# A change to a kernel

A Trainium2 kernel in Tile for eight cores. Each change is traced through the code before it is run; then its result is given, and at the end why.

## The inputs

From the reference program:

~~~python
D_MODEL = 1024
BATCH = 1
SEQ = 1024
DEPTH = 1
GRID_W = 64
D_MIX = D_MODEL
D_ATTN = D_MIX // 2
D_FOUR = D_MIX - D_ATTN
N_HEADS_A = 8
HEAD_DIM = D_ATTN // N_HEADS_A
WIN_H = 8
WIN_W = 16
N_FOUR_GROUPS = 8
FOUR_GROUP_DIM = D_FOUR // N_FOUR_GROUPS
D_PROJ = 3 * D_ATTN + D_FOUR
N_EXPERT_GROUPS = 4
EXPERTS_PER_GROUP = 8
N_EXPERTS = N_EXPERT_GROUPS * EXPERTS_PER_GROUP
TOP_K_FINE = 2
D_EXPERT = D_MODEL // 4
RMS_EPS = 1e-6
kernel_name = "hymba_natten_fnet_hiermoe_encoder"
_drawn_inputs = setup_float32
def setup_float32(seed: int = 0) -> dict:
    key = jax.random.key(0)
    ks = jax.random.split(key, 18)
    f32 = jnp.float32
    nrm = lambda k, shape, s: jax.random.normal(k, shape, f32) * s
    gain = lambda k, shape: 1.0 + 0.05 * jax.random.normal(k, shape, f32)
    return {
        "x": jax.random.normal(ks[0], (BATCH, SEQ, D_MODEL), f32),
        "norm_mix": gain(ks[1], (DEPTH, D_MODEL)),
        "w_in": nrm(ks[2], (DEPTH, D_MODEL, D_PROJ), D_MODEL ** -0.5),
        "rpb": nrm(ks[3], (DEPTH, N_HEADS_A, 2 * WIN_H - 1, 2 * WIN_W - 1), 0.5),
        "w_four": nrm(ks[4], (DEPTH, N_FOUR_GROUPS, FOUR_GROUP_DIM, FOUR_GROUP_DIM), FOUR_GROUP_DIM ** -0.5),
        "b_four": nrm(ks[5], (DEPTH, D_FOUR), 0.02),
        "g_attn_out": gain(ks[6], (DEPTH, D_ATTN)),
        "g_four_out": gain(ks[7], (DEPTH, D_FOUR)),
        "w_out": nrm(ks[8], (DEPTH, D_MIX, D_MODEL), D_MIX ** -0.5),
        "norm_moe": gain(ks[9], (DEPTH, D_MODEL)),
        "w_router_coarse": nrm(ks[10], (DEPTH, D_MODEL, N_EXPERT_GROUPS), D_MODEL ** -0.5),
        "b_router_coarse": nrm(ks[11], (DEPTH, N_EXPERT_GROUPS), 0.01),
        "w_router_fine": nrm(ks[12], (DEPTH, D_MODEL, N_EXPERTS), D_MODEL ** -0.5),
        "b_router_fine": nrm(ks[13], (DEPTH, N_EXPERTS), 0.01),
        "w_gate": nrm(ks[14], (DEPTH, N_EXPERTS, D_MODEL, D_EXPERT), D_MODEL ** -0.5),
        "w_up": nrm(ks[15], (DEPTH, N_EXPERTS, D_MODEL, D_EXPERT), D_MODEL ** -0.5),
        "w_down": nrm(ks[16], (DEPTH, N_EXPERTS, D_EXPERT, D_MODEL), D_EXPERT ** -0.5),
        "norm_final": gain(ks[17], (D_MODEL,)),
    }
def setup_float32(seed=0):
    import zlib
    import numpy as np
    out = dict(_drawn_inputs(seed))
    spreads = {}
    factors = {'b_router_coarse': 13.188, 'b_router_fine': 4.128}
    for name, (base, spread) in spreads.items():
        noise = np.random.default_rng([zlib.crc32(name.encode()), seed]).standard_normal(out[name].shape)
        drawn = base * np.exp(spread * noise) if base else spread * noise
        out[name] = __import__('jax').numpy.asarray(drawn.astype(out[name].dtype))
    for name, factor in factors.items():
        out[name] = (out[name] * factor).astype(out[name].dtype)
    return out
def setup_inputs():
    return {k: jnp.asarray(v).astype(jnp.bfloat16) for k, v in setup_float32(0).items()}
~~~

## The kernel

This version passes the check below.

~~~python
import contextlib
import numpy as np
import ml_dtypes
import concourse.bass as bass
import concourse.tile as tile
from concourse import mybir
F32 = mybir.dt.float32
BF = mybir.dt.bfloat16
U32 = mybir.dt.uint32
OP = mybir.AluOpType
AF = mybir.ActivationFunctionType
AX = mybir.AxisListType
CORES = ("core_a", "core_b", "hbm")
GROUPS = [list(range(8))]
EPS = 1e-6
NEG = -1.0e30
def input_shard_spec():
    return {
        "rpb": (None, CORES, None, None),
        "w_four": (None, CORES, None, None),
        "b_four": (None, CORES),
        "w_gate": (None, CORES, None, None),
        "w_up": (None, CORES, None, None),
        "w_down": (None, CORES, None, None),
    }
def _consts():
    bf = ml_dtypes.bfloat16
    p = np.arange(128)
    ident = np.eye(128)
    flip = np.zeros((128, 128))
    for h in range(2):
        for i in range(64):
            flip[64 * h + i, 64 * h + 63 - i] = 1.0
    upper = (p[:, None] < p[None, :]).astype(float)
    ones = np.ones((128, 128))
    slots = np.tile(np.arange(1, 129)[None, :], (128, 1))
    q = 63 - (p % 64)
    cs = np.clip(q - 8, 0, 48)
    kc = np.arange(64)
    mask = np.where((kc[None] >= cs[:, None]) & (kc[None] < cs[:, None] + 16), 0.0, NEG)
    c = np.arange(64)
    ang = 2 * np.pi * ((c[:, None] * c[None]) % 64) / 64
    ch = np.zeros((128, 128))
    ch[:64, :64] = np.cos(ang) / 8
    ch[:64, 64:] = np.sin(ang) / 8
    alt = np.zeros((128, 1024))
    alt[0] = np.where(np.arange(1024) % 2 == 0, 1.0, -1.0) / 32
    alt[1] = 1.0
    tw = np.zeros((128, 8, 4, 7))
    tw[..., 0] = p[:, None, None]
    tw[..., 1] = 128.0 * np.arange(8)[None, :, None] - 4096.0
    tw[..., 4] = 1.0
    early = np.concatenate([ident, ones, flip, mask, ch], axis=1).astype(bf)
    late = np.concatenate([alt, upper, slots, tw.reshape(128, -1)], axis=1).astype(bf)
    t = np.arange(512)
    k = np.arange(513)
    ang = 2 * np.pi * ((t[:, None] * k[None]) % 1024) / 1024
    dft = np.stack([np.cos(ang) / 32, -np.sin(ang) / 32])
    dft = dft.reshape(2, 4, 128, 513).transpose(2, 0, 1, 3).reshape(128, -1).astype(bf)
    io = np.zeros((128, 2), np.float32)
    io[:, 0] = p
    io[:, 1] = -p
    return early, late, dft, io
def kernel(tc, ins, outs):
    nc = tc.nc
    early_np, late_np, dft_np, io_np = _consts()
    cd = [nc.inline_tensor(a, name=n) for a, n in
          ((early_np, "early"), (late_np, "late"), (dft_np, "dft"), (io_np, "iotas"))]
    E = mybir.EngineType
    with contextlib.ExitStack() as st:
        st.enter_context(tc.manual_schedule(engines={E.PE, E.DVE, E.Activation, E.SP}))
        _body(tc, nc, ins, outs[0], st, cd)
def _body(tc, nc, ins, out, st, cd):
    V, S, G, T, SY = nc.vector, nc.scalar, nc.gpsimd, nc.tensor, nc.sync
    early_d, late_d, dft_d, io_d = cd
    sb = st.enter_context(tc.tile_pool(name="sb", bufs=1))
    wk = st.enter_context(tc.tile_pool(name="wk", bufs=2))
    ps = st.enter_context(tc.tile_pool(name="ps", bufs=5, space=bass.MemoryType.PSUM))
    pt = st.enter_context(tc.tile_pool(name="pt", bufs=3, space=bass.MemoryType.PSUM))
    dr = st.enter_context(tc.tile_pool(name="dr", bufs=1, space=bass.MemoryType.DRAM))
    def mm():
        return ps.tile([128, 512], F32, name="mm", tag="mm")
    def tp():
        return pt.tile([128, 1024], BF, name="tp", tag="tp")
    def after(ins_, dep):
        tc.add_manual_dep(ins_.ins, dep.ins.name,
                          mybir.DependencyInfo(mybir.DependencyClass.Sync, mybir.DependencyReason.DATA),
                          reason="paced load")
    early = sb.tile([128, early_d.shape[1]], BF, name="earlyt")
    xa = sb.tile([128, 8, 1024], BF, name="xa", tag="xa")
    wi = sb.tile([128, 8, 4, 64], BF, name="wi")
    gmix = sb.tile([128, 8], BF, name="gmix")
    x2 = ins["x"][0]
    def load_x(q, i):
        q.dma_start(out=xa[:, i, :], in_=x2[i * 128 : (i + 1) * 128, :])
    S.dma_start(out=early[:], in_=early_d[:, :])
    load_x(SY, 0)
    S.dma_start(out=gmix[:], in_=ins["norm_mix"][0, :].rearrange("(p k) -> p k", k=8))
    load_x(SY, 1)
    load_x(S, 2)
    load_x(SY, 3)
    pid = SY.partition_id()
    for b in range(4):
        SY.dma_start(
            out=wi[:, :, b, :],
            in_=ins["w_in"][0, :, bass.ds(pid * 64 + b * 512, 64)].rearrange("(p k) c -> p k c", k=8),
        )
    for i in range(4, 8):
        load_x(SY, i)
    ident, ones, flip = early[:, 0:128], early[:, 128:256], early[:, 256:384]
    mask, chd = early[:, 384:448], early[:, 448:576]
    half = sb.tile([128, 8], F32, name="half")
    G.memset(half[:], -0.5)
    rp = sb.tile([15, 160], BF, name="rp")
    G.memset(rp[:], 0.0)
    G.dma_start(out=rp[:, 64:95], in_=ins["rpb"][0, 0])
    rp_d = dr.tile([15, 160], BF, name="rp_d")
    G.dma_start(out=rp_d[:, :], in_=rp[:])
    bt = sb.tile([128, 15, 64], BF, name="bt")
    full = rp_d[:, :]
    toep = bass.AP(tensor=full.tensor, offset=full.offset + 16, ap=[[1, 64], [160, 15], [1, 64]])
    wf = sb.tile([64, 64], BF, name="wf")
    G.dma_start(out=wf[:], in_=ins["w_four"][0, 0])
    ab2 = sb.tile([2, 64], BF, name="ab2")
    G.dma_start(out=ab2[1:2, :], in_=ins["b_four"][:, :])
    G.dma_start(out=bt[0:64], in_=toep)
    G.dma_start(out=bt[64:128], in_=toep)
    dft = sb.tile([128, 2, 4, 1024], BF, name="dftt", tag="dftt")
    SY.dma_start(out=dft[:, :, :, 0:513].rearrange("p a i k -> p (a i) k"),
                 in_=dft_d[:, :].rearrange("p (i k) -> p i k", k=513))
    late = sb.tile([128, late_d.shape[1]], BF, name="latet")
    SY.dma_start(out=late[:], in_=late_d[:, :])
    ga = sb.tile([128, 2, 4], BF, name="ga")
    SY.dma_start(out=ga[:, 0, :], in_=ins["g_attn_out"][0, :].rearrange("(p k) -> p k", k=4))
    SY.dma_start(out=ga[:, 1, :], in_=ins["g_four_out"][0, :].rearrange("(p k) -> p k", k=4))
    wo = sb.tile([128, 2, 4, 1024], BF, name="wo")
    for a in (1, 0):
        SY.dma_start(out=wo[:, a], in_=ins["w_out"][0, a * 512 : a * 512 + 512, :].rearrange("(p k) d -> p k d", k=4))
    alt, upper, slots = late[:, 0:1024], late[:, 1024:1152], late[:, 1152:1280]
    tw = late[:, 1280:1504].rearrange("p (r e c) -> p r e c", r=8, e=4)
    xo = sb.tile([128, 1024], BF, name="xo")
    SY.dma_start(out=xo[:], in_=ins["x"][0, bass.ds(pid * 128, 128), :])
    gmoe = sb.tile([128, 1024], BF, name="gmoe")
    SY.dma_start(out=gmoe[:], in_=ins["norm_moe"][0:1, :].to_broadcast([128, 1024]))
    wr = sb.tile([128, 8, 40], BF, name="wr")
    G.memset(wr[:], 0.0)
    SY.dma_start(out=wr[:, :, 0:4], in_=ins["w_router_coarse"][0].rearrange("(p k) c -> p k c", k=8))
    SY.dma_start(out=wr[:, :, 8:40], in_=ins["w_router_fine"][0].rearrange("(p k) c -> p k c", k=8))
    br = sb.tile([128, 40], BF, name="br")
    G.memset(br[:], NEG)
    SY.dma_start(out=br[:, 0:4], in_=ins["b_router_coarse"][0:1, :].to_broadcast([128, 4]))
    SY.dma_start(out=br[:, 8:40], in_=ins["b_router_fine"][0:1, :].to_broadcast([128, 32]))
    io = sb.tile([128, 2], F32, name="io")
    SY.dma_start(out=io[:], in_=io_d[:, :])
    gfin = sb.tile([128, 1024], BF, name="gfin")
    wgu = sb.tile([128, 4, 8, 2, 256], BF, name="wgu")
    wd = sb.tile([128, 4, 2, 1024], BF, name="wd")
    hg_d = dr.tile([1024, 1024], BF, name="hg_d")
    y_d = dr.tile([4224, 1024], BF, name="y_d")
    zero = sb.tile([128, 1024], BF, name="zero")
    xe = [sb.tile([128, 1024], BF, name=f"xe{e}") for e in range(4)]
    def load_expert(e, dep):
        a = SY.dma_start(out=wgu[:, e, :, 0, :], in_=ins["w_gate"][0, e].rearrange("(p k) f -> p k f", k=8))
        if dep is not None:
            after(a, dep)
        SY.dma_start(out=wgu[:, e, :, 1, :], in_=ins["w_up"][0, e].rearrange("(p k) f -> p k f", k=8))
        SY.dma_start(out=wd[:, e], in_=ins["w_down"][0, e].rearrange("(p k) d -> p k d", k=2))
    gmf = sb.tile([128, 8], F32, name="gmf")
    V.tensor_copy(out=gmf[:], in_=gmix[:])
    pm = mm()
    T.matmul(pm[64:128, 0:64], lhsT=chd[0:64, 0:64], rhs=wf[:], start=True, stop=True)
    T.matmul(pm[64:128, 64:128], lhsT=chd[0:64, 64:128], rhs=wf[:], start=True, stop=True)
    mx = sb.tile([128, 128], BF, name="mx")
    my = sb.tile([128, 128], BF, name="my")
    xT = sb.tile([128, 8, 1024], BF, name="xT", tag="xT")
    ss = sb.tile([128, 8], F32, name="ss")
    ws = sb.tile([128, 8, 256], BF, name="ws")
    rstd = sb.tile([128, 8], F32, name="rstd")
    rb = sb.tile([128, 1024], F32, name="rb")
    qT = sb.tile([64, 1024], BF, name="qT")
    kT = sb.tile([64, 1024], BF, name="kT")
    vu = sb.tile([128, 1024], BF, name="vu")
    ur = sb.tile([128, 1025], BF, name="ur")
    G.memset(ur[:, 0:1], 0.0)
    ve = sb.tile([128, 8, 64], BF, name="ve")
    vo = sb.tile([128, 8, 64], BF, name="vo")
    ms = sb.tile([128, 8], F32, name="ms")
    def transpose_x(i):
        t = tp()
        for k in range(8):
            T.transpose(t[:, k * 128 : (k + 1) * 128], xa[:, i, bass.ds(k, 128, step=8)], ident)
        V.tensor_copy(out=xT[:, :, i * 128 : (i + 1) * 128], in_=t[:].rearrange("p (k t) -> p k t", k=8))
        junk = wk.tile([128, 1024], BF, name="junk", tag="junk")
        S.activation(junk[:], xa[:, i, :], AF.Square, accum_out=ss[:, i : i + 1])
    def row_scale(h):
        c4 = slice(4 * h, 4 * h + 4)
        hs = slice(512 * h, 512 * h + 512)
        V.tensor_scalar(ms[:, c4], ss[:, c4], 1.0 / 1024, EPS, op0=OP.mult, op1=OP.add)
        G.tensor_tensor(rstd[:, c4], ms[:, c4], half[:, 0:4], op=OP.pow)
        pr = mm()
        for i in range(4):
            dg = wk.tile([128, 128], BF, name="dg", tag="dg")
            V.tensor_scalar(dg[:], ident, rstd[:, 4 * h + i : 4 * h + i + 1], None, op0=OP.mult)
            T.matmul(pr[:, i * 128 : (i + 1) * 128], lhsT=ones, rhs=dg[:], start=True, stop=True)
        S.copy(out=rb[:, hs], in_=pr[:])
    def project(h, c0):
        p_ = mm()
        hs = slice(512 * h, 512 * h + 512)
        for k in range(8):
            T.matmul(p_[:], lhsT=ws[:, k, c0 : c0 + 128], rhs=xT[:, k, hs], start=k == 0, stop=k == 7)
        return p_
    def put_qk(h, pq):
        hs = slice(512 * h, 512 * h + 512)
        V.tensor_tensor(qT[:, hs], pq[0:64, :], rb[0:64, hs], op=OP.mult)
        V.scalar_tensor_tensor(kT[:, hs], pq[64:128, :], 0.125, rb[64:128, hs], op0=OP.mult, op1=OP.mult)
    def put_vu(h, pv):
        hs = slice(512 * h, 512 * h + 512)
        V.tensor_tensor(vu[:, hs], pv[:], rb[:, hs], op=OP.mult)
        one = vu[64:128, 512 * h + 511 : 512 * h + 512]
        back = bass.AP(tensor=one.tensor, offset=one.offset, ap=[list(one.ap[0]), [-1, 512]])
        G.tensor_copy(out=ur[64:128, 513 - 512 * h : 1025 - 512 * h], in_=back)
    def v_tiles(dst, first, n, shift):
        p1 = mm()
        for i in range(n):
            T.matmul(p1[:, i * 64 : (i + 1) * 64],
                     lhsT=vu[0:64, shift + (first + i) * 128 : shift + (first + i + 1) * 128],
                     rhs=ident[0:64, 0:64], start=True, stop=True)
        S.copy(out=dst[:, first : first + n], in_=p1[:, 0 : n * 64].rearrange("p (i c) -> p i c", i=n))
    for i in range(4):
        transpose_x(i)
    for k in range(8):
        V.tensor_scalar(ws[:, k, :], wi[:, k].rearrange("p b c -> p (b c)"), gmf[:, k : k + 1], None, op0=OP.mult)
    V.tensor_copy(out=mx[64:128, :], in_=pm[64:128, 0:128])
    V.tensor_copy(out=my[64:128, 0:64], in_=pm[64:128, 0:64])
    V.tensor_scalar(my[64:128, 64:128], pm[64:128, 64:128], -1.0, None, op0=OP.mult)
    V.tensor_tensor(bt[:], bt[:], mask.unsqueeze(1).to_broadcast([128, 15, 64]), op=OP.add)
    pq0 = project(0, 0)
    transpose_x(4)
    row_scale(0)
    pv0 = project(0, 128)
    put_qk(0, pq0)
    transpose_x(5)
    put_vu(0, pv0)
    transpose_x(6)
    transpose_x(7)
    v_tiles(ve, 0, 4, 0)
    pq1 = project(1, 0)
    row_scale(1)
    pv1 = project(1, 128)
    put_qk(1, pq1)
    put_vu(1, pv1)
    for a in range(2):
        one = dft[:, a, :, 511:512]
        src = bass.AP(tensor=one.tensor, offset=one.offset, ap=[list(one.ap[0]), list(one.ap[1]), [-1, 511]])
        G.tensor_copy(out=dft[:, a, :, 513:1024], in_=src)
    G.memset(zero[:], 0.0)
    gaf = sb.tile([128, 8], F32, name="gaf")
    G.tensor_copy(out=gaf[:], in_=ga[:].rearrange("p a k -> p (a k)"))
    fs = sb.tile([128, 8, 64], BF, name="fs")
    fr = sb.tile([128, 8, 64], BF, name="fr")
    os_ = sb.tile([128, 8, 64], BF, name="os_")
    orr = sb.tile([128, 8, 64], BF, name="orr")
    abt = sb.tile([128, 4, 128], BF, name="abt")
    fo = {}
    def fourier_in():
        pa = mm()
        for i in range(4):
            T.matmul(pa[:, i * 128 : (i + 1) * 128], lhsT=vu[64:128, i * 128 : (i + 1) * 128],
                     rhs=mx[64:128, :], start=True, stop=False)
            T.matmul(pa[:, i * 128 : (i + 1) * 128], lhsT=ur[64:128, i * 128 : (i + 1) * 128],
                     rhs=my[64:128, :], start=False, stop=True)
        S.copy(out=abt[:], in_=pa[:].rearrange("p (i c) -> p i c", i=4))
        p5 = mm()
        T.matmul(p5[0:1, 0:64], lhsT=vu[64:128, 512:513], rhs=mx[64:128, 0:64], start=True, stop=True)
        V.tensor_copy(out=ab2[0:1, :], in_=p5[0:1, 0:64])
    def fourier_out(js):
        if "py" not in fo:
            fo["py"] = mm()
            fo["bn"] = sb.tile([128, 4, 64], BF, name="bn")
        py = fo["py"]
        for j in js:
            o64 = py[:, j * 64 : (j + 1) * 64]
            cols = slice(128 * j, 128 * j + 128)
            for i in range(4):
                T.matmul(o64, lhsT=dft[:, 0, i, cols], rhs=abt[:, i, 0:64], start=i == 0, stop=False)
                T.matmul(o64, lhsT=dft[:, 1, i, cols], rhs=abt[:, i, 64:128] if j < 4 else fo["bn"][:, i, :],
                         start=False, stop=False)
            T.matmul(o64, lhsT=alt[0:2, j * 128 : (j + 1) * 128], rhs=ab2[:], start=False, stop=True)
    stash = {}
    def scores(j):
        re, ro = 2 * j, 2 * j + 1
        se, so = min(max(re - 4, 0), 8), min(max(ro - 4, 0), 8)
        de, do = se - re + 7, so - ro + 7
        sc = mm()
        for h, (r, s0, d0) in enumerate(((re, se, de), (ro, so, do))):
            hp = slice(64 * h, 64 * h + 64)
            T.matmul(sc[hp, :], lhsT=flip[0:64, 0:64], rhs=bt[0:64, d0 : d0 + 8, :], start=True, stop=False)
        for h, (r, s0, d0) in enumerate(((re, se, de), (ro, so, do))):
            hp = slice(64 * h, 64 * h + 64)
            T.matmul(sc[hp, :], lhsT=qT[:, r * 64 : r * 64 + 64], rhs=kT[:, s0 * 64 : s0 * 64 + 512],
                     start=False, stop=True)
        nm = wk.tile([128, 1], F32, name="nm", tag="nm")
        V.tensor_reduce(nm[:], sc[:], axis=AX.X, op=OP.max, negate=True)
        pr_ = wk.tile([128, 512], BF, name="prb", tag="prb")
        rs = wk.tile([128, 1], F32, name="rs", tag="rs")
        S.activation(pr_[:], sc[:], AF.Exp, bias=nm[:], accum_out=rs[:])
        stash[j] = (pr_, rs, se, so)
    def weights_t(j):
        pr_, rs, se, so = stash[j]
        t = tp()
        for k in range(4):
            T.transpose(t[:, k * 128 : (k + 1) * 128], pr_[:, k * 128 : (k + 1) * 128], ident)
        ri = wk.tile([128, 1], F32, name="ri", tag="ri")
        V.reciprocal(out=ri[:], in_=rs[:])
        pT = wk.tile([128, 512], BF, name="pT", tag="pT")
        if j % 2 == 0:
            V.tensor_copy(out=pT[:], in_=t[:, 0:512])
        else:
            S.copy(out=pT[:], in_=t[:, 0:512])
        stash[j] = (pT, ri, se, so)
    def values(j):
        pT, ri, se, so = stash[j]
        po = mm()
        for k in range(4):
            for h, s0 in ((0, se), (1, so)):
                vt = ve[:, s0 // 2 + k] if s0 % 2 == 0 else vo[:, s0 // 2 + k]
                T.matmul(po[64 * h : 64 * h + 64, 0:64], lhsT=pT[:, k * 128 + 64 * h : k * 128 + 64 * h + 64],
                         rhs=vt, start=k == 0, stop=k == 3)
        return V.tensor_scalar(os_[:, j, :], po[:, 0:64], ri[:], None, op0=OP.mult)
    rr = sb.tile([128, 2], F32, name="rr")
    rq = sb.tile([128, 2], F32, name="rq")
    hh = sb.tile([128, 1024], F32, name="hh")
    hb = sb.tile([128, 1024], F32, name="hb")
    hg = sb.tile([128, 1024], BF, name="hg")
    h2 = sb.tile([128, 4], F32, name="h2")
    def out_proj(a, src, dst, base, tail=None):
        flat = src[:].rearrange("p r c -> p (r c)")
        t = tp()
        for k in range(4):
            T.transpose(t[:, k * 128 : (k + 1) * 128], flat[:, bass.ds(k, 128, step=4)], ident)
        mT = wk.tile([128, 512], BF, name="mT", tag="mT")
        V.tensor_copy(out=mT[:], in_=t[:, 0:512])
        junk = wk.tile([128, 1024], BF, name="junk", tag="junk")
        S.activation(junk[:, 0:512], flat, AF.Square, accum_out=rr[:, a : a + 1])
        V.tensor_scalar(rr[:, a : a + 1], rr[:, a : a + 1], 1.0 / 512, EPS, op0=OP.mult, op1=OP.add)
        G.tensor_tensor(rq[:, a : a + 1], rr[:, a : a + 1], half[:, 0:1], op=OP.pow)
        for n in range(2):
            p_ = mm()
            ns = slice(n * 512, (n + 1) * 512)
            for k in range(4):
                T.matmul(p_[:], lhsT=mT[:, k * 128 : (k + 1) * 128], rhs=wo[:, a, k, ns], start=k == 0, stop=k == 3)
            V.scalar_tensor_tensor(dst[:, ns], p_[:], rq[:, a : a + 1], base[:, ns], op0=OP.mult, op1=OP.add)
            if tail is not None:
                tail(n, ns)
    cm = tc.collective(replica_groups=GROUPS, shared_outs=[fr[:], orr[:]], sems=2)
    cc = cm.__enter__()
    def send(o_, i_, sem, **pat):
        inc = cc.remote_dma_broadcast_einops(o_, i_, remote_sem=sem, **pat)
        cc.wait_inc(sem, inc, acquire=[o_])
    scores(0)
    v_tiles(ve, 4, 4, 0)
    v_tiles(vo, 0, 7, 64)
    fourier_in()
    fo["py"] = mm()
    fo["bn"] = sb.tile([128, 4, 64], BF, name="bn")
    V.tensor_scalar(fo["bn"][:], abt[:, :, 64:128], -1.0, None, op0=OP.mult)
    last = None
    for step in range(1, 10):
        if step < 8:
            scores(step)
        if step <= 8:
            weights_t(step - 1)
        if step >= 2:
            last = values(step - 2)
            if step in (3, 6):
                load_expert(step // 3 - 1, last)
        if step <= 4:
            fourier_out((2 * step - 2, 2 * step - 1))
        if step == 4:
            S.copy(out=fs[:], in_=fo["py"][:].rearrange("p (i c) -> p i c", i=8))
            send(fr[:], fs[:], cc.sems[0], rearrange="R p S f -> S p R f")
        if 2 <= step <= 9:
            c = 4 + (step - 2) if step < 6 else step - 6
            V.tensor_scalar(wo[:, c // 4, c % 4, :], wo[:, c // 4, c % 4, :], gaf[:, c : c + 1], None, op0=OP.mult)
        if step == 8:
            out_proj(1, fr, hb, xo)
    send(orr[:], os_[:], cc.sems[1], rearrange="R p S f -> S p R f")
    cm.__exit__(None, None, None)
    w5s = sb.tile([128, 8, 5], F32, name="w5s")
    w5 = sb.tile([128, 8, 5], F32, name="w5")
    cm = tc.collective(replica_groups=GROUPS, shared_outs=[hg_d[:, :], w5[:]], sems=2)
    cc = cm.__enter__()
    def tail(n, ns):
        V.tensor_tensor(hg[:, ns], hh[:, ns], gmoe[:, ns], op=OP.mult)
        junk = wk.tile([128, 1024], BF, name="junk", tag="junk")
        S.activation(junk[:, 0:512], hh[:, ns], AF.Square, accum_out=h2[:, n : n + 1])
    out_proj(0, orr, hh, hb, tail)
    load_expert(2, None)
    send(hg_d[:, :], hg[:], cc.sems[0], repeat="R p f -> S (R p) f")
    t = tp()
    for k in range(8):
        T.transpose(t[:, k * 128 : (k + 1) * 128], hg[:, bass.ds(k, 128, step=8)], ident)
    hT = sb.tile([128, 1024], BF, name="hT")
    V.tensor_tensor(h2[:, 2:3], h2[:, 0:1], h2[:, 1:2], op=OP.add)
    V.tensor_scalar(h2[:, 2:3], h2[:, 2:3], 1.0 / 1024, EPS, op0=OP.mult, op1=OP.add)
    G.tensor_tensor(h2[:, 3:4], h2[:, 2:3], half[:, 0:1], op=OP.pow)
    V.tensor_copy(out=hT[:, 0:512], in_=t[:, 0:512])
    S.copy(out=hT[:, 512:1024], in_=t[:, 512:1024])
    pl = mm()
    for k in range(8):
        T.matmul(pl[:, 0:40], lhsT=hT[:, k * 128 : (k + 1) * 128], rhs=wr[:, k, :], start=k == 0, stop=k == 7)
    lg = sb.tile([128, 40], F32, name="lg")
    V.scalar_tensor_tensor(lg[:], pl[:, 0:40], h2[:, 3:4], br[:], op0=OP.mult, op1=OP.add)
    sm = sb.tile([128, 16], F32, name="sm")
    fm = sb.tile([128, 4, 8], F32, name="fm")
    fe = sb.tile([128, 32], F32, name="fe")
    f8 = sb.tile([128, 8], F32, name="f8")
    V.tensor_reduce(sm[:, 0:1], lg[:, 0:4], axis=AX.X, op=OP.max, negate=True)
    S.activation(sm[:, 4:8], lg[:, 0:4], AF.Exp, bias=sm[:, 0:1], accum_out=sm[:, 1:2])
    V.tensor_scalar(sm[:, 8:12], lg[:, 0:4], sm[:, 0:1], 0.0, op0=OP.add, op1=OP.is_lt)
    V.scalar_tensor_tensor(fm[:], sm[:, 8:12].unsqueeze(2).to_broadcast([128, 4, 8]), NEG,
                           lg[:, 8:40].rearrange("p (g e) -> p g e", g=4), op0=OP.mult, op1=OP.add)
    fmf = fm[:].rearrange("p g e -> p (g e)")
    V.max(out=f8[:], in_=fmf)
    V.tensor_scalar(sm[:, 2:3], f8[:, 0:1], -1.0, None, op0=OP.mult)
    S.activation(fe[:], fmf, AF.Exp, bias=sm[:, 2:3])
    V.scalar_tensor_tensor(fe[:], fmf, f8[:, 1:2], fe[:], op0=OP.is_ge, op1=OP.mult, accum_out=sm[:, 3:4])
    V.tensor_tensor(sm[:, 12:13], sm[:, 3:4], sm[:, 1:2], op=OP.mult)
    V.reciprocal(out=sm[:, 13:14], in_=sm[:, 12:13])
    V.tensor_scalar(w5s[:, :, 0:4], fe[:].rearrange("p (s e) -> p s e", s=8), sm[:, 13:14], None, op0=OP.mult)
    V.tensor_copy(out=w5s[:, :, 4:5], in_=h2[:, 3:4].unsqueeze(1).to_broadcast([128, 8, 1]))
    send(w5[:], w5s[:], cc.sems[1], rearrange="R p S f -> S p R f")
    cm.__exit__(None, None, None)
    yq = sb.tile([128, 8, 1024], BF, name="yq", tag="xa")
    og = sb.tile([128, 8, 1024], BF, name="og", tag="xT")
    for e in range(4):
        G.memset(xe[e][:], 0.0)
    load_expert(3, None)
    for i in range(8):
        SY.dma_start(out=y_d[i * 128 : (i + 1) * 128, :], in_=zero[:])
    SY.dma_start(out=gfin[:], in_=ins["norm_final"][:].unsqueeze(0).to_broadcast([128, 1024]))
    w4 = w5[:, :, 0:4]
    mb = sb.tile([128, 8, 4], BF, name="mb")
    mbf = mb[:].rearrange("p r e -> p (r e)")
    V.tensor_scalar(mb[:], w4, 0.0, None, op0=OP.is_gt)
    pp_ = mm()
    T.matmul(pp_[:, 0:32], lhsT=upper, rhs=mbf, start=True, stop=False)
    for s in range(1, 8):
        T.matmul(pp_[:, 4 * s : 32], lhsT=ones, rhs=mbf[:, 0 : 32 - 4 * s], start=False, stop=s == 7)
    tws = sb.tile([128, 8, 4, 7], BF, name="tws")
    V.tensor_copy(out=tws[:], in_=tw)
    V.tensor_copy(out=tws[:, :, :, 2], in_=w4)
    V.tensor_tensor(tws[:, :, :, 3], w4, tws[:, :, :, 2], op=OP.subtract)
    rb5 = w5[:, :, 4:5].to_broadcast([128, 8, 4])
    V.tensor_copy(out=tws[:, :, :, 5], in_=rb5)
    V.tensor_tensor(tws[:, :, :, 6], rb5, tws[:, :, :, 5], op=OP.subtract)
    pos = sb.tile([128, 32], F32, name="pos")
    V.scalar_tensor_tensor(pos[:], pp_[:, 0:32], 1.0, mbf, op0=OP.add, op1=OP.mult)
    oh = sb.tile([128, 32, 128], BF, name="oh", tag="dftt")
    igf = sb.tile([128, 4], F32, name="igf")
    ig = sb.tile([128, 4], U32, name="ig")
    isc = sb.tile([128, 4], U32, name="isc")
    isf = sb.tile([128, 4], F32, name="isf")
    sv = sb.tile([128, 4, 2], F32, name="sv")
    for e in range(4):
        px = mm()
        for r in range(8):
            c = r * 4 + e
            V.tensor_scalar(oh[:, c, :], slots, pos[:, c : c + 1], None, op0=OP.is_equal)
            T.matmul(px[:, 0:7], lhsT=oh[:, c, :], rhs=tws[:, r, e, :], start=r == 0, stop=r == 7)
        ec = slice(e, e + 1)
        sl = wk.tile([128, 7], F32, name="sl", tag="sl")
        V.tensor_copy(out=sl[:], in_=px[:, 0:7])
        V.scalar_tensor_tensor(ig[:, ec], sl[:, 0:1], 4096.0, sl[:, 1:2], op0=OP.add, op1=OP.add)
        G.indirect_dma_start(
            out=xe[e][:], out_offset=None, in_=hg_d[:, :],
            in_offset=bass.IndirectOffsetOnAxis(ap=ig[:, ec], axis=0),
            bounds_check=1023, oob_is_err=False,
        )
        V.scalar_tensor_tensor(igf[:, ec], sl[:, 0:1], 4096.0, sl[:, 1:2], op0=OP.add, op1=OP.add)
        V.scalar_tensor_tensor(isf[:, ec], sl[:, 4:5], io[:, 1:2], igf[:, ec], op0=OP.mult, op1=OP.add)
        V.tensor_scalar(isc[:, ec], isf[:, ec], io[:, 0:1], None, op0=OP.add)
        V.tensor_tensor(sv[:, e, 1:2], sl[:, 5:6], sl[:, 6:7], op=OP.add)
        V.tensor_tensor(sv[:, e, 0:1], sl[:, 2:3], sl[:, 3:4], op=OP.add)
        V.tensor_tensor(sv[:, e, 0:1], sv[:, e, 0:1], sv[:, e, 1:2], op=OP.mult)
    ex = {}
    def gather_t(e):
        t = tp()
        for k in range(8):
            T.transpose(t[:, k * 128 : (k + 1) * 128], xe[e][:, bass.ds(k, 128, step=8)], ident)
        xeT = wk.tile([128, 1024], BF, name="xeT", tag="xeT")
        V.tensor_copy(out=xeT[:, 0:512], in_=t[:, 0:512])
        S.copy(out=xeT[:, 512:1024], in_=t[:, 512:1024])
        ex[e] = xeT
    def gate_up(e):
        xeT = ex[e]
        pg = mm()
        for k in range(8):
            T.matmul(pg[:], lhsT=xeT[:, k * 128 : (k + 1) * 128],
                     rhs=wgu[:, e, k].rearrange("p a f -> p (a f)"), start=k == 0, stop=k == 7)
        sg = wk.tile([128, 256], F32, name="sg", tag="sg")
        S.activation(sg[:], pg[:, 0:256], AF.Silu, scale=sv[:, e, 1:2])
        hd = wk.tile([128, 256], BF, name="hd", tag="hd")
        V.scalar_tensor_tensor(hd[:], pg[:, 256:512], sv[:, e, 0:1], sg[:], op0=OP.mult, op1=OP.mult)
        ex[e] = hd
    def down(e):
        hd = ex[e]
        t2 = tp()
        for k in range(2):
            T.transpose(t2[:, k * 128 : (k + 1) * 128], hd[:, bass.ds(k, 128, step=2)], ident)
        hdT = wk.tile([128, 256], BF, name="hdT", tag="hdT")
        V.tensor_copy(out=hdT[:], in_=t2[:, 0:256])
        ye = wk.tile([128, 1024], BF, name="ye", tag="ye")
        for n in range(2):
            py_ = mm()
            for k in range(2):
                T.matmul(py_[:], lhsT=hdT[:, k * 128 : (k + 1) * 128],
                         rhs=wd[:, e, k, n * 512 : (n + 1) * 512], start=k == 0, stop=k == 1)
            if n == 0:
                V.tensor_copy(out=ye[:, 0:512], in_=py_[:])
            else:
                S.copy(out=ye[:, 512:1024], in_=py_[:])
        G.indirect_dma_start(
            out=y_d[:, :], out_offset=bass.IndirectOffsetOnAxis(ap=isc[:, e : e + 1], axis=0),
            in_=ye[:], in_offset=None, compute_op=OP.add,
        )
    gather_t(0)
    gate_up(0)
    for e in range(4):
        if e < 3:
            gather_t(e + 1)
            gate_up(e + 1)
        down(e)
    cm = tc.collective(replica_groups=GROUPS, shared_outs=[yq[:], og[:]], sems=6)
    cc = cm.__enter__()
    NQ = 4
    W = 1024 // NQ
    for c in range(NQ):
        cs_ = slice(c * W, (c + 1) * W)
        send(yq[:, :, cs_], y_d[0:1024, cs_], cc.sems[c], rearrange="R (S p) f -> S p R f")
    h3 = sb.tile([128, 8], F32, name="h3")
    zg = sb.tile([128, 1024], F32, name="zg")
    for c in range(NQ):
        cs_ = slice(c * W, (c + 1) * W)
        pz = mm()
        for r in range(8):
            T.matmul(pz[:, 0:W], lhsT=ident, rhs=yq[:, r, cs_], start=r == 0, stop=r == 7)
        V.tensor_tensor(hh[:, cs_], hh[:, cs_], pz[:, 0:W], op=OP.add)
        junk = wk.tile([128, 1024], BF, name="junk", tag="junk")
        S.activation(junk[:, 0:W], hh[:, cs_], AF.Square, accum_out=h3[:, c : c + 1])
        V.tensor_tensor(zg[:, cs_], hh[:, cs_], gfin[:, cs_], op=OP.mult)
    V.tensor_reduce(h3[:, 4:5], h3[:, 0:NQ], axis=AX.X, op=OP.add)
    V.tensor_scalar(h3[:, 4:5], h3[:, 4:5], 1.0 / 1024, EPS, op0=OP.mult, op1=OP.add)
    G.tensor_tensor(h3[:, 5:6], h3[:, 4:5], half[:, 0:1], op=OP.pow)
    of = sb.tile([128, 1024], BF, name="of")
    ot = out[0].rearrange("(r p) d -> p r d", p=128)
    V.tensor_scalar(of[:, 0:512], zg[:, 0:512], h3[:, 5:6], None, op0=OP.mult)
    S.activation(of[:, 512:1024], zg[:, 512:1024], AF.Copy, scale=h3[:, 5:6])
    for n in range(2):
        ns = slice(n * 512, (n + 1) * 512)
        send(og[:, :, ns], of[:, ns], cc.sems[4 + n], repeat="R p f -> S p R f")
        SY.dma_start(out=ot[:, :, ns], in_=og[:, :, ns])
    cm.__exit__(None, None, None)
~~~

## The check

Each version is built for the chip and then run in the instruction-level simulator with its race detector on. The run must end, and the outputs must be finite and agree with the reference within bounds. A version can fail by a data race, a semaphore race, a deadlock, NaN or inf, wrong values, a read of memory that it has not written, or a refusal by the build. The simulator fills memory that was never written with NaN and refuses most reads of bytes that still belong to an earlier tile. Tile gives a tile its slot at its first write; tiles of one tag take their slots in the order in which the code first writes them, while other ready work may be reordered; a deadlock over slots is found when the kernel is built. The race detector takes semaphore waits and drains, with what follows from them, as order. Queue order serves between TensorE's matmuls and transposes, except in the row-tile case below; on another engine it does not order a compute instruction's write after an earlier compute instruction's read, whatever the distance. It also counts as data races, when nothing orders them, two engines on one PSUM bank and 32-partition quadrant, reads included; two matmuls from different row tiles of one tiling mode into one bank and quadrant; and two Pool instructions in which different Q7 cores both read or both write the same 16 partitions, the cores being counted from each operand's start partition. A wait on an engine's compute instruction covers its earlier compute instructions. Most reads of SBUF or PSUM bytes last written under another tensor's name are refused, padding included.

## Change 1, to the kernel above

~~~diff
--- before.py
+++ after.py
@@ -4,6 +4,12 @@
 import concourse.bass as bass
 import concourse.tile as tile
 from concourse import mybir
+from concourse.libnrt import (
+    TRN2_NUM_CORES_PER_NODE,
+    PhysicalAddress,
+    get_dma_mask_from_physical,
+    logical_to_physical_core_id,
+)
 F32 = mybir.dt.float32
 BF = mybir.dt.bfloat16
 U32 = mybir.dt.uint32
@@ -61,6 +67,28 @@
     io[:, 0] = p
     io[:, 1] = -p
     return early, late, dft, io
+def _route(phys, logical, node_id):
+    dst = logical_to_physical_core_id(logical - logical % 8, node_id, trn_type="TRN2")
+    return dst, get_dma_mask_from_physical(phys, dst)
+def _routes_alike():
+    return all(
+        logical_to_physical_core_id(g, 0, trn_type="TRN2") == logical_to_physical_core_id(g, 1, trn_type="TRN2")
+        for g in range(TRN2_NUM_CORES_PER_NODE)
+    )
+def _gather_on_first(tc, cc, pieces):
+    n = TRN2_NUM_CORES_PER_NODE if _routes_alike() else 4 * TRN2_NUM_CORES_PER_NODE
+    total = sum(
+        bin(_route(logical_to_physical_core_id(r, 0, trn_type="TRN2"), r, 0)[1]).count("1") for r in range(1, 8)
+    )
+    for arm in tc.SwitchCoreId([mybir.EngineType.Pool], n=n):
+        rank = arm.logical % 8
+        dst, mask = _route(arm.pa.phys, arm.logical, arm.node_id_4)
+        pa = PhysicalAddress.from_phys(dst)
+        for o_, i_, sem in pieces:
+            if rank == 0:
+                cc.wait_inc(sem, total, acquire=[o_])
+            else:
+                cc.remote_dma(o_[:, rank, :], i_, remote_sem=sem, pid=pa.pnc, routing_id=pa.rid, dma_engine_mask=mask)
 def kernel(tc, ins, outs):
     nc = tc.nc
     early_np, late_np, dft_np, io_np = _consts()
@@ -116,15 +144,14 @@
     G.dma_start(out=rp[:, 64:95], in_=ins["rpb"][0, 0])
     rp_d = dr.tile([15, 160], BF, name="rp_d")
     G.dma_start(out=rp_d[:, :], in_=rp[:])
-    bt = sb.tile([128, 15, 64], BF, name="bt")
+    bt = sb.tile([64, 15, 64], BF, name="bt")
     full = rp_d[:, :]
     toep = bass.AP(tensor=full.tensor, offset=full.offset + 16, ap=[[1, 64], [160, 15], [1, 64]])
     wf = sb.tile([64, 64], BF, name="wf")
     G.dma_start(out=wf[:], in_=ins["w_four"][0, 0])
     ab2 = sb.tile([2, 64], BF, name="ab2")
     G.dma_start(out=ab2[1:2, :], in_=ins["b_four"][:, :])
-    G.dma_start(out=bt[0:64], in_=toep)
-    G.dma_start(out=bt[64:128], in_=toep)
+    G.dma_start(out=bt[:], in_=toep)
     dft = sb.tile([128, 2, 4, 1024], BF, name="dftt", tag="dftt")
     SY.dma_start(out=dft[:, :, :, 0:513].rearrange("p a i k -> p (a i) k"),
                  in_=dft_d[:, :].rearrange("p (i k) -> p i k", k=513))
@@ -165,6 +192,12 @@
             after(a, dep)
         SY.dma_start(out=wgu[:, e, :, 1, :], in_=ins["w_up"][0, e].rearrange("(p k) f -> p k f", k=8))
         SY.dma_start(out=wd[:, e], in_=ins["w_down"][0, e].rearrange("(p k) d -> p k d", k=2))
+    for e in range(4):
+        load_expert(e, None)
+    G.memset(zero[:], 0.0)
+    SY.dma_start(out=gfin[:], in_=ins["norm_final"][:].unsqueeze(0).to_broadcast([128, 1024]))
+    for i in range(8):
+        SY.dma_start(out=y_d[i * 128 : (i + 1) * 128, :], in_=zero[:])
     gmf = sb.tile([128, 8], F32, name="gmf")
     V.tensor_copy(out=gmf[:], in_=gmix[:])
     pm = mm()
@@ -233,7 +266,6 @@
     V.tensor_copy(out=mx[64:128, :], in_=pm[64:128, 0:128])
     V.tensor_copy(out=my[64:128, 0:64], in_=pm[64:128, 0:64])
     V.tensor_scalar(my[64:128, 64:128], pm[64:128, 64:128], -1.0, None, op0=OP.mult)
-    V.tensor_tensor(bt[:], bt[:], mask.unsqueeze(1).to_broadcast([128, 15, 64]), op=OP.add)
     pq0 = project(0, 0)
     transpose_x(4)
     row_scale(0)
@@ -241,6 +273,7 @@
     put_qk(0, pq0)
     transpose_x(5)
     put_vu(0, pv0)
+    V.tensor_tensor(bt[:], bt[:], mask[0:64].unsqueeze(1).to_broadcast([64, 15, 64]), op=OP.add)
     transpose_x(6)
     transpose_x(7)
     v_tiles(ve, 0, 4, 0)
@@ -253,7 +286,6 @@
         one = dft[:, a, :, 511:512]
         src = bass.AP(tensor=one.tensor, offset=one.offset, ap=[list(one.ap[0]), list(one.ap[1]), [-1, 511]])
         G.tensor_copy(out=dft[:, a, :, 513:1024], in_=src)
-    G.memset(zero[:], 0.0)
     gaf = sb.tile([128, 8], F32, name="gaf")
     G.tensor_copy(out=gaf[:], in_=ga[:].rearrange("p a k -> p (a k)"))
     fs = sb.tile([128, 8, 64], BF, name="fs")
@@ -294,7 +326,7 @@
         sc = mm()
         for h, (r, s0, d0) in enumerate(((re, se, de), (ro, so, do))):
             hp = slice(64 * h, 64 * h + 64)
-            T.matmul(sc[hp, :], lhsT=flip[0:64, 0:64], rhs=bt[0:64, d0 : d0 + 8, :], start=True, stop=False)
+            T.matmul(sc[hp, :], lhsT=flip[0:64, 0:64], rhs=bt[:, d0 : d0 + 8, :], start=True, stop=False)
         for h, (r, s0, d0) in enumerate(((re, se, de), (ro, so, do))):
             hp = slice(64 * h, 64 * h + 64)
             T.matmul(sc[hp, :], lhsT=qT[:, r * 64 : r * 64 + 64], rhs=kT[:, s0 * 64 : s0 * 64 + 512],
@@ -372,8 +404,6 @@
             weights_t(step - 1)
         if step >= 2:
             last = values(step - 2)
-            if step in (3, 6):
-                load_expert(step // 3 - 1, last)
         if step <= 4:
             fourier_out((2 * step - 2, 2 * step - 1))
         if step == 4:
@@ -395,7 +425,6 @@
         junk = wk.tile([128, 1024], BF, name="junk", tag="junk")
         S.activation(junk[:, 0:512], hh[:, ns], AF.Square, accum_out=h2[:, n : n + 1])
     out_proj(0, orr, hh, hb, tail)
-    load_expert(2, None)
     send(hg_d[:, :], hg[:], cc.sems[0], repeat="R p f -> S (R p) f")
     t = tp()
     for k in range(8):
@@ -435,10 +464,6 @@
     og = sb.tile([128, 8, 1024], BF, name="og", tag="xT")
     for e in range(4):
         G.memset(xe[e][:], 0.0)
-    load_expert(3, None)
-    for i in range(8):
-        SY.dma_start(out=y_d[i * 128 : (i + 1) * 128, :], in_=zero[:])
-    SY.dma_start(out=gfin[:], in_=ins["norm_final"][:].unsqueeze(0).to_broadcast([128, 1024]))
     w4 = w5[:, :, 0:4]
     mb = sb.tile([128, 8, 4], BF, name="mb")
     mbf = mb[:].rearrange("p r e -> p (r e)")
@@ -462,7 +487,7 @@
     isc = sb.tile([128, 4], U32, name="isc")
     isf = sb.tile([128, 4], F32, name="isf")
     sv = sb.tile([128, 4, 2], F32, name="sv")
-    for e in range(4):
+    def slot_list(e):
         px = mm()
         for r in range(8):
             c = r * 4 + e
@@ -483,7 +508,7 @@
         V.tensor_tensor(sv[:, e, 1:2], sl[:, 5:6], sl[:, 6:7], op=OP.add)
         V.tensor_tensor(sv[:, e, 0:1], sl[:, 2:3], sl[:, 3:4], op=OP.add)
         V.tensor_tensor(sv[:, e, 0:1], sv[:, e, 0:1], sv[:, e, 1:2], op=OP.mult)
-    ex = {}
+    ex, hx = {}, {}
     def gather_t(e):
         t = tp()
         for k in range(8):
@@ -502,9 +527,9 @@
         S.activation(sg[:], pg[:, 0:256], AF.Silu, scale=sv[:, e, 1:2])
         hd = wk.tile([128, 256], BF, name="hd", tag="hd")
         V.scalar_tensor_tensor(hd[:], pg[:, 256:512], sv[:, e, 0:1], sg[:], op0=OP.mult, op1=OP.mult)
-        ex[e] = hd
+        hx[e] = hd
     def down(e):
-        hd = ex[e]
+        hd = hx[e]
         t2 = tp()
         for k in range(2):
             T.transpose(t2[:, k * 128 : (k + 1) * 128], hd[:, bass.ds(k, 128, step=2)], ident)
@@ -524,13 +549,22 @@
             out=y_d[:, :], out_offset=bass.IndirectOffsetOnAxis(ap=isc[:, e : e + 1], axis=0),
             in_=ye[:], in_offset=None, compute_op=OP.add,
         )
+    slot_list(0)
+    slot_list(1)
+    slot_list(2)
     gather_t(0)
+    slot_list(3)
+    gather_t(1)
     gate_up(0)
-    for e in range(4):
-        if e < 3:
-            gather_t(e + 1)
-            gate_up(e + 1)
-        down(e)
+    gather_t(2)
+    gate_up(1)
+    down(0)
+    gather_t(3)
+    gate_up(2)
+    down(1)
+    gate_up(3)
+    down(2)
+    down(3)
     cm = tc.collective(replica_groups=GROUPS, shared_outs=[yq[:], og[:]], sems=6)
     cc = cm.__enter__()
     NQ = 4
@@ -556,8 +590,10 @@
     ot = out[0].rearrange("(r p) d -> p r d", p=128)
     V.tensor_scalar(of[:, 0:512], zg[:, 0:512], h3[:, 5:6], None, op0=OP.mult)
     S.activation(of[:, 512:1024], zg[:, 512:1024], AF.Copy, scale=h3[:, 5:6])
-    for n in range(2):
-        ns = slice(n * 512, (n + 1) * 512)
-        send(og[:, :, ns], of[:, ns], cc.sems[4 + n], repeat="R p f -> S p R f")
-        SY.dma_start(out=ot[:, :, ns], in_=og[:, :, ns])
+    halves = [slice(n * 512, (n + 1) * 512) for n in range(2)]
+    _gather_on_first(tc, cc, [(og[:, :, ns], of[:, ns], cc.sems[4 + n]) for n, ns in enumerate(halves)])
     cm.__exit__(None, None, None)
+    with tc.If(pid == 0):
+        for ns in halves:
+            SY.dma_start(out=ot[:, 0, ns], in_=of[:, ns])
+            SY.dma_start(out=ot[:, 1:8, ns], in_=og[:, 1:8, ns])
~~~

### Trace

1. Diff hunks in order.
 - Imports: four routing helpers from `concourse.libnrt`.
 - New `_route`, `_routes_alike`, `_gather_on_first`: a Pool switch over core ids, with remote DMAs into `o_[:, rank, :]` and a wait on rank 0.
 - `bt`: [128,15,64] becomes [64,15,64]; one `toep` DMA instead of two.
 - All four `load_expert`, `memset(zero)`, the `gfin` load and eight `y_d` zero stores move before `gmf`.
 - The `bt` mask add moves after `put_vu(0, pv0)`, with `mask[0:64]`.
 - The old zero memset goes; `scores` reads `bt[:, ...]`; the old expert loads and stores go.
 - The expert phase becomes `slot_list`, with `ex` and `hx` separate and a new order (tags mm, tp, sl, xeT, sg, hd, hdT, ye).
 - The output: broadcast of `of` becomes a gather to rank 0, then stores under `tc.If(pid == 0)`.

2. `bt`. Does any reader need partitions 64 to 127? The sole matmul reader took `bt[0:64, d0 : d0 + 8, :]` before, with `lhsT=flip[0:64, 0:64]` for both h. K is 64 on both operands. The mask comes from `q = 63 - (p % 64)`, and rows 0 to 63 hold every q. `mask[0:64].unsqueeze(1).to_broadcast([64, 15, 64])` matches `bt`. Both SBUF inputs start at partition 0, so the cross-quadrant hang in the Trainium skill's Vector engine page does not arise. Bytes per partition stay 1920. The add still precedes `scores(0)`. This closes.

3. Early loads. Is any name used before its definition? `zero`, `gfin`, `wgu`, `wd` and `y_d` are all created above `load_expert`, and the loop follows it. Their slots are in `sb` and `dr`, with no shared tag, so nothing earlier is evicted and the total is unchanged. `dep` is None on all four calls, so `after` is skipped.

4. Can the early SP queue block? The first `y_d` store waits for `G.memset(zero[:], 0.0)`. Pool work written before that is memsets of `half`, `rp`, `wr`, `br` and DMAs of `rp`, `rp_d`, `wf`, `ab2`, `bt`; none needs a later SP instruction. After the eight stores SP has nothing to issue until the final `If`. No cycle.

5. `y_d` order. The zero stores cover rows 0 to 1023; accumulates come in `down`, and the reader is `send(yq..., y_d[0:1024, cs_] ...)`. The stores are written earlier in program order, on the same tile, so the automatic dependencies still put the first accumulate behind them. Valid slots give row p+128r: `igf` is that token, `isf` subtracts p of the slot, `isc` adds it back. Empty slots give 4096+p, at most 4223, inside [4224,1024] and outside the read rows.

6. New expert order: sl0, sl1, sl2, g0, sl3, g1, u0, g2, u1, d0, g3, u2, d1, u3, d2, d3. Tag xeT has two slots.
 - g0 takes A, g1 takes B. g2 takes A after u0, its last reader. g3 takes B after u1.
 - No writer precedes the release of its slot in PE, DVE or ACT order.
 - Tag hd: u0 A, u1 B, d0 reads A, u2 takes A, d1 reads B, u3 takes B, then d2 and d3. Clean.
 - With a single dictionary, u0 would have kept `hd` under key 0 while `ex[1]` held `xeT`; that also works, and the split `hx` keeps keys distinct.

7. Remaining tags. sl (two slots) is consumed by DVE inside each `slot_list`, so slot_list(2) reuses slot A after DVE's own reads. tp (three slots): each tile is copied out in the same helper, `t` by DVE and ACT, `t2` by DVE; the fourth, in d0, waits for g0's copies, which precede. sg is read by DVE inside `gate_up`, hdT by PE inside `down`. ye: d2 waits for scatter 0, whose `ye` comes from d0 and whose index comes from slot_list(0). mm: px, pg and py_ are each drained by their helper. The deepest case has PE waiting on earlier DVE and ACT instructions only. No slot cycle.

8. Does DVE order cross Pool? gather_t(0) copies wait on transposes, which wait on the gather of `xe[0]`, which needs `ig[:, 0]`, already written. slot_list(3) sits behind that wait but gather 0 does not need it. Pool is not under `manual_schedule` and its gather 3 needs only slot_list(3). `sv[:, e]` is written before `gate_up(e)` for every e: e=3 is written before u0. This closes.

9. The gather's shapes. For n=0, `og[:, :, 0:512]` sliced by `[:, rank, :]` is [128,512], equal to `of[:, 0:512]`. Ranks 1 to 7 write seven disjoint planes of rank 0's `og`, per half. `of` is written by DVE and ACT before the call, so the Pool arms depend on both.

10. Semaphore count. `total` sums set bits of the masks for r=1..7 to rank 0; each sender uses the mask from the same `_route` for its own core. Could the wait pass early? Only the full sum satisfies it, and sems[4] and sems[5] are separate, so halves cannot fill each other. The Trainium skill's DMA page says the full count across participating engines means that data has landed. That one remote DMA posts one increment per masked engine is not visible in the printed lines; the code assumes it consistently.

11. Could a remote write hit `og` while rank 0 still reads `xT` there? `xT`'s last reads are in `project(1, 128)`. A sender computes `of` only after receiving `yq` from rank 0, long after, and `shared_outs=[yq[:], og[:]]` declares `og`. Ordered.

12. Reads after exit. On rank 0 the stores read `of[:, ns]` for plane 0 and `og[:, 1:8, ns]`; the unwritten `og[:, 0]` is never read. The wait names `acquire=[o_]`, which the SP reads depend on. Other ranks skip the `If`, so they do not read their unwritten `og`. `pid` is SP's value and the body holds only SP DMAs, each legal from SBUF to DRAM. Shapes: [128,512], then [128,7,512].

13. Output coverage. Rank 0 writes planes 0 and 1..7 for both halves: all 1024 rows, 1024 columns. Ranks 1 to 7 write nothing to `out`. Would an unwritten copy be compared? Before, every core wrote the whole output with no race, so each core holds a replica. Which replica is read is not printed; if all are, NaN would show. The printed lines do not settle it.

14. Forecast. Steps 2 to 9 close from the code. The riskiest new access is SP's read of `og[:, 1:8, ns]`, closed by `cc.wait_inc(sem, total, acquire=[o_])`. Residual risks are the replicas on cores 1 to 7 (NaN), then the increment count (hang). Neither is shown to fail, so a pass is the likelier outcome.

Verdict before the run: it passes the check (chance of passing: 70 in 100).

### Result

The version passed the check.

## Why change 1 passed

A near version read memory that it had not written, or went out of bounds:

~~~text
concourse.bass_interp.WorkerFailure: Worker process crashed during simulation: 2 (exit code 1), 3 (exit code 1), 4 (exit code 1), 5 (exit code 1), 6 (exit code 1), 8 (exit code 1)
Worker 2 raised RuntimeError: Attempt to read data for sbuf tensor og_878 (id: 131) accessed memory that's potentially conflicting with
- xT_206 (line 208, id: 35)
(The other workers' errors are in this exception's `raised`, and on stderr.)
~~~

From that version to this one:

~~~diff
--- before.py
+++ after.py
@@ -593,6 +593,7 @@
     halves = [slice(n * 512, (n + 1) * 512) for n in range(2)]
     _gather_on_first(tc, cc, [(og[:, :, ns], of[:, ns], cc.sems[4 + n]) for n, ns in enumerate(halves)])
-    for ns in halves:
-        SY.dma_start(out=ot[:, 0, ns], in_=of[:, ns])
-        SY.dma_start(out=ot[:, 1:8, ns], in_=og[:, 1:8, ns])
     cm.__exit__(None, None, None)
+    with tc.If(pid == 0):
+        for ns in halves:
+            SY.dma_start(out=ot[:, 0, ns], in_=of[:, ns])
+            SY.dma_start(out=ot[:, 1:8, ns], in_=og[:, 1:8, ns])
~~~

The gather fills only rank 0. In `_gather_on_first` ranks 1 to 7 run `cc.remote_dma(o_[:, rank, :], ...)` towards rank 0, so their own `og` is never written. `og` is `tag="xT"`, and its bytes there still belong to `xT`.

The near version stored `og[:, 1:8, ns]` on every core. Its message says that the read of `og_878` met `xT_206`: printed for worker 2, with 2, 3, 4, 5, 6 and 8 listed as crashed. Worker 1 is likely rank 0; worker 7's absence is unexplained. The check's rule decides: most reads of bytes that still belong to an earlier tile are refused, and this one was. A semaphore count cannot help, since no data arrives on those cores.

`with tc.If(pid == 0):` confines the stores to the core that receives the planes. There they read `of` for plane 0 and `og[:, 1:8, ns]` for the seven sent planes, and `acquire=[o_]` makes the later reads of `og` wait for the count; after the join a dependent waits for the largest count over the arms. The diff also moves the stores past `cm.__exit__`; what that move alone does was not run. The kernel before the change filled `og` everywhere with `repeat="R p f -> S p R f"`.

On a chip. No chip run of this version is shown, and a pass in the simulator leaves that open.

The trace in hindsight. Step 12 decided it: other ranks "do not read their unwritten `og`", and that read is exactly what the near version made. Step 14 credits `cc.wait_inc(sem, total, acquire=[o_])` for the risk; that line orders rank 0's read, while the `If` is what protects ranks 1 to 7.

One statement is false. Step 8: "gather 3 needs only slot_list(3)". It also needs `G.memset(xe[e][:], 0.0)` for e = 3 and the arrived `hg_d`; both are written earlier, so no cycle follows.

Step 10 rested on unprinted increments per masked engine, and step 13 on which output copy is compared. The pass settles both for the simulator: the count is met, and the stores from rank 0 suffice for the check.

To carry over. When a broadcast becomes a gather to one core, check that every later read of the destination runs only on that core, especially where the destination reuses an earlier tile's tag; a semaphore count does not make the bytes written on the others.
